# A change to a kernel

A Trainium2 kernel in raw Bass for eight cores. Each change is traced through the code before it is run; then its result is given, and at the end why.

## The inputs

From the reference program:

~~~python
D_MODEL = 2048
BATCH = 4
SEQ = 4096
DEPTH = 1
N_DIFF_HEADS = 6
HEAD_DIM = 128
V_HEAD_DIM = 2 * HEAD_DIM
ATTN_QK_WIDTH = N_DIFF_HEADS * 2 * HEAD_DIM
ATTN_V_WIDTH = N_DIFF_HEADS * V_HEAD_DIM
LAYER_INDEX = 1
LAMBDA_INIT = 0.8 - 0.6 * math.exp(-0.3 * (LAYER_INDEX - 1))
Q_BLOCK = 128
ROPE_THETA = 500000.0
ROT_DIM = HEAD_DIM // 4
N_FOURIER_GROUPS = 4
FOURIER_GROUP_DIM = 128
FOURIER_WIDTH = N_FOURIER_GROUPS * FOURIER_GROUP_DIM
Q_END = ATTN_QK_WIDTH
K_END = Q_END + ATTN_QK_WIDTH
V_END = K_END + ATTN_V_WIDTH
F_END = V_END + FOURIER_WIDTH
GA_END = F_END + D_MODEL
GF_END = GA_END + D_MODEL
IN_WIDTH = GF_END
D_FF = ((8 * D_MODEL // 3 + 255) // 256) * 256
RMS_EPS = 1e-5
kernel_name = "gated_diffattn_fnet_hybrid_block"
def setup_inputs(seed: int = 0) -> dict:
    key = jax.random.key(seed)
    ks = jax.random.split(key, 16)
    f32 = jnp.float32
    def dense(k, fan_in, fan_out):
        return jax.random.normal(k, (fan_in, fan_out), f32) * fan_in ** -0.5
    return {
        "x": jax.random.normal(ks[0], (BATCH, SEQ, D_MODEL), f32),
        "g_mix": 1.0 + 0.02 * jax.random.normal(ks[1], (D_MODEL,), f32),
        "w_in": dense(ks[2], D_MODEL, IN_WIDTH),
        "lambda_q1": 0.1 * jax.random.normal(ks[3], (HEAD_DIM,), f32),
        "lambda_k1": 0.1 * jax.random.normal(ks[4], (HEAD_DIM,), f32),
        "lambda_q2": 0.1 * jax.random.normal(ks[5], (HEAD_DIM,), f32),
        "lambda_k2": 0.1 * jax.random.normal(ks[6], (HEAD_DIM,), f32),
        "g_subln": 1.0 + 0.02 * jax.random.normal(ks[7], (V_HEAD_DIM,), f32),
        "w_attn_branch": dense(ks[8], ATTN_V_WIDTH, D_MODEL),
        "w_four_branch": dense(ks[9], FOURIER_WIDTH, D_MODEL),
        "w_out": dense(ks[10], D_MODEL, D_MODEL),
        "g_ffn": 1.0 + 0.02 * jax.random.normal(ks[11], (D_MODEL,), f32),
        "w_gate": dense(ks[12], D_MODEL, D_FF),
        "w_up": dense(ks[13], D_MODEL, D_FF),
        "w_down": dense(ks[14], D_FF, D_MODEL),
        "g_final": 1.0 + 0.02 * jax.random.normal(ks[15], (D_MODEL,), f32),
    }
~~~

## The kernel

This version passes the check below. Parts that the changes do not touch are left out, as marked.

~~~python
import contextlib
import math
import numpy as np
import ml_dtypes
import concourse.bass as bass
import concourse.mybir as mybir
from concourse.bass_utils import run_bass_kernel_spmd
F32 = mybir.dt.float32
BF16 = mybir.dt.bfloat16
AF = mybir.ActivationFunctionType
ALU = mybir.AluOpType
AX = mybir.AxisListType
D = 2048
S_FULL = 4096
T_OWN = 2048
NH = 6
# ... lines 17 to 22 left out
EPS = 1e-5
ROPE_THETA = 500000.0
K1 = 1024
BASE = 16512
# ... lines 27 to 34 left out
    def mark(self, *key):
        self.n += self.step
        self.counts[(self.name, key)] = self.n
        self.counts[(self.name, 'end')] = self.n
        return self.sem, self.step
    def when(self, *key):
        if self.final:
            return self.sem, self.counts[(self.name, key)]
        return self.sem, 1
    def end(self):
        if self.final:
            return self.sem, self.counts[(self.name, 'end')]
        return self.sem, 1
# ... lines 48 to 51 left out
    def wait_ge(self, sem, value):
        if self.met.get(sem.name, 0) < value:
            self.met[sem.name] = value
            self.eng.wait_ge(sem, value)
# ... lines 56 to 61 left out
    def take(self, name, shape, dt):
        size = (4 if dt == F32 else 2) * int(np.prod(shape[1:]))
        off = self.at
        self.at += (size + 31) // 32 * 32
        assert self.at <= self.hi, (name, self.at)
        return self.nc.alloc_sbuf_tensor_at(self.tag + name, shape, dt, offset=BASE + off)
FORM_STEPS = 41
def projection_plan():
    pair = [(2 * i, 2 * i + 1) for i in range(34)]
    qkv, gate, kv = pair[:18], pair[18:], pair[6:18]
# ... lines 72 to 89 left out
    for P, (lo, hi) in ((1, w1), (2, w2), (3, w3)):
        slots = [(i, s) for i in range(lo, hi) for s in range(4) if order[i][0] == 'u']
        for s in range(FORM_STEPS):
            at_slot.setdefault(slots[s * len(slots) // FORM_STEPS], []).append((P, s))
    uses = []
# ... lines 95 to 99 left out
    def bank(key):
# ... lines 101 to 103 left out
    for i, (kd, P, m) in enumerate(order):
# ... lines 105 to 114 left out
        else:
# ... lines 116 to 129 left out
            nxt = bool(nu) and order[nu[0]][2] != m
# ... lines 131 to 152 left out
HOP = {0: 0, 1: 1, 2: 1, 3: 0}
# ... lines 154 to 163 left out
def projection_stage(g):
    nc, sig, dsig, pb = g.nc, g.sig, g.dsig, g.pb
    entries, uses, loads, last_use = projection_plan()
# ... lines 167 to 200 left out
    copied = sig("copied")
# ... lines 202 to 204 left out
    def bank_free(use):
        key = uses[use]
        if key[0] == 'f':
            return evicted.when('f', *key[1:])
        _, i, b = key
        e = entries[i]
        if b == 1:
            return summed.when(i, 'x7')
        if b == 2:
            return summed.when(i, 'y6')
        if b == 3:
            return summed.when(i, 'r3') if e['rope'] else evicted.when(i, 'o3')
        return evicted.when(i, 'o4')
    def out_free(n):
        return stored[n % 4].when(n - 4)
    def dest(m, P):
        c0 = P * 1024
# ... lines 222 to 232 left out
    def pe(e, w):
        def form(steps):
            for P, s in steps:
# ... lines 236 to 241 left out
                for j in range(2):
                    ins = e.matmul(pb[6 + j][:], lhsT=onesb[:], rhs=sqb[s % 2][:, j * 512:(j + 1) * 512], start=s == 0, stop=s == 15, skip_group_check=True)
                ins.then_inc(*sq_sum.mark(P, s))
        def prod(u, n, b, first):
            P, i = u['P'], u['i']
            use = u['bank'][b]
# ... lines 248 to 260 left out
            for k in range(8):
                w.wait_ge(*formed.when(P, k, c))
                ins = e.matmul(pb[use % 6][:], lhsT=lhs(k), rhs=hop[HOP[P]][:, c, k, :], start=first and k == 0, stop=k == 7, skip_group_check=True)
            ins.then_inc(*product.mark(i, n))
        for u in entries:
            P, i = u['P'], u['i']
            form(u['pre'])
            if u['kind'] == 'f':
                for t in range(2):
                    for q in range(2):
                        sl = slice((t * 2 + q) * 128, (t * 2 + q + 1) * 128)
                        use = u['bank'][t][q]
                        if use >= 6:
                            w.wait_ge(*bank_free(use - 6))
                        for k in range(16):
# ... lines 276 to 279 left out
                            ins = e.matmul(pb[use % 6][:], lhsT=hop[HOP[P]][:, c, k % 8, sl], rhs=wview(wi % 6)[:, k % 4, :], start=k == 0, stop=k == 15)
# ... lines 281 to 297 left out
    def act(e, w):
        def form(steps):
            for P, s in steps:
                if s == 16:
# ... lines 302 to 304 left out
                    for j in range(2):
                        sl = slice(j * 512, (j + 1) * 512)
                        e.activation(out=acc[0][:, sl], in_=pb[6 + j][:], func=AF.Ln, scale=1.0 / D, bias=epb[:, 0:1]).then_inc(*r_act.mark('ln', P, j))
                    for j in range(2):
                        sl = slice(j * 512, (j + 1) * 512)
# ... lines 310 to 364 left out
    def dve(e, w):
# ... lines 366 to 419 left out
        def rope(src, P, j, dst, i, tag, tail):
            sl = slice(j * 512, (j + 1) * 512)
# ... lines 422 to 439 left out
        for u in entries:
# ... lines 441 to 451 left out
            nxt = u['next_w']
            w.wait_ge(*product.when(i, 4))
            w.wait_ge(*copied.when(i))
            e.tensor_tensor(out=X[:], in0=B[4][:], in1=X[:], op=ALU.add).then_inc(*summed.mark(i, 'x4'))
# ... lines 456 to 460 left out
            e.tensor_tensor(out=Y[:], in0=B[1][:], in1=X[:], op=ALU.add).then_inc(*summed.mark(i, 'y1'))
# ... lines 462 to 480 left out
            if u['rope'] or u['kind2'] == 'g':
                e.tensor_tensor(out=X[:], in0=B[1][:], in1=X[:], op=ALU.add).then_inc(*summed.mark(i, 'x7'))
# ... lines 483 to 485 left out
            else:
                if n1 >= 4:
                    w.wait_ge(*out_free(n1))
                e.tensor_tensor(out=O1[:, 0:512], in0=B[1][:], in1=X[:], op=ALU.add).then_inc(*summed.mark(i, 'x7'))
            w.wait_ge(*product.when(i, 6))
            w.wait_ge(*summed.when(i, 'y2'))
            e.tensor_tensor(out=Y[:], in0=B[2][:], in1=Y[:], op=ALU.add).then_inc(*summed.mark(i, 'y6'))
            form(u['slots'][3])
    def pool(e, w):
        issued = [0]
        def issue(k):
            for _ in range(k):
# ... lines 498 to 501 left out
                kind, q, _ = loads[n]
                if n >= 6:
                    k0, _, i0 = loads[n - 6]
# ... lines 505 to 511 left out
                else:
                    e.dma_start(out=wr[n % 6][:], in_=g.w_z[q]).then_inc(*w_in[n % 6].mark(n))
# ... lines 514 to 582 left out
                e.dma_start(out=dst, in_=src).then_inc(*stored[n % 4].mark(n))
    return pe, act, dve, pool, sp
def head_rows(i):
    r = [(2 * (i // 4), (i % 4) * 16, 0, 16), (2 * (i // 4), 64 + (i % 4) * 16, 16, 16)]
    a = i * 96
    got = 0
    while got < 96:
        z, o = (a + got) // 128, (a + got) % 128
        n = min(128 - o, 96 - got)
        r.append((2 * z + 1 if z < 3 else 6 + z - 3, o, 32 + got, n))
        got += n
    return r
# ... lines 595 to 690 stand in the diff
    c_set = sig("c_set")
    lam_exp = sig("lam_exp")
    scored = sig("scored")
    exped = sig("exped")
    ratio = sig("ratio")
    mixed = sig("mixed")
    valued = sig("valued")
    gated = sig("gated")
    gcopied = sig("gcopied")
    copied = sig("o_copied")
    sqd = sig("sqd")
# ... lines 702 to 709 stand in the diff
    PART = [(0, 1536), (1536, 3072), (3072, 4096)]
    scale = 1.0 / math.sqrt(128.0)
    gates_done = {}
    for i in range(N + 1):
        for s in range(24):
            for a in slots[i][s]:
                if a[0] == 'g' and a[2] == 15:
                    gates_done.setdefault((i, s), []).append(a[1])
    def bank_free(key):
# ... lines 719 to 726 stand in the diff
            w.wait_ge(*s.end())
        def score(T):
            n, t = T // 6, T % 6
            c, part = t // 3, t % 3
# ... lines 731 to 743 stand in the diff
                o, k = a[1], a[2]
# ... lines 745 to 792 stand in the diff
        e.activation(out=lam_s[:, 2:4], in_=lam_s[:, 0:2], func=AF.Exp, scale=1.0).then_inc(*lam_exp.mark())
        for T in range(T_ALL):
            n, t = T // 6, T % 6
            c, part = t // 3, t % 3
            lo, hi = PART[part]
# ... lines 798 to 847 stand in the diff
            if i > 0:
                w.wait_ge(*o_out.when(i - 1))
            for j in range(2):
# ... lines 851 to 857 stand in the diff
        e.tensor_tensor(out=lam_w[:, 1, :], in0=lam_in[:, 2, :], in1=lam_in[:, 3, :], op=ALU.mult).then_inc(*c_set.mark('m1'))
        w.wait_ge(*c_set.when('m1'))
        e.reduce_sum(out=lam_s[:, 0:1], in_=lam_w[:, 0, :], axis=AX.X).then_inc(*c_set.mark('l0'))
        e.reduce_sum(out=lam_s[:, 1:2], in_=lam_w[:, 1, :], axis=AX.X).then_inc(*c_set.mark('lsum'))
        w.wait_ge(*lam_exp.when())
        e.tensor_tensor(out=lam_s[:, 4:5], in0=lam_s[:, 3:4], in1=lam_s[:, 2:3], op=ALU.subtract).then_inc(*c_set.mark('ld'))
        w.wait_ge(*c_set.when('ld'))
        e.tensor_scalar(out=lam_s[:, 5:6], in0=lam_s[:, 4:5], scalar1=-LAMBDA_INIT, scalar2=None, op0=ALU.add).then_inc(*c_set.mark('lam'))
        w.wait_ge(*c_set.when('lam'))
        late = []
        for T in range(T_ALL):
            i, s = T // 24, T % 24
            if T % 6 == 0 and T > 0:
                mix(T // 6 - 1)
# ... lines 872 to 892 stand in the diff
    def pool(e, w):
# ... lines 894 to 902 stand in the diff
                if i > 0 and j == 0:
# ... lines 904 to 911 stand in the diff
                square(i - 2)
            for s in range(24):
                for o in gates_done.get((i, s), []):
                    if o % 2 == 1 and nxt < 32:
                        load_weight(nxt)
                        nxt += 1
        square(N - 1)
    def sp(e, w):
# ... lines 920 to 935 stand in the diff
                w.wait_ge(*scored.when(24 * (i - 1) - 1))
            for c in range(2):
                for (m, o, p0, n) in head_rows(2 * h + c):
                    e.dma_start(out=qh[i % 2][p0:p0 + n, c, :], in_=g.q_scr[m, o:o + n, qb * 512:(qb + 1) * 512]).then_inc(*q_in[i % 2].mark(i))
        def transpose(n):
            i, qt = n // 4, n % 4
            if i >= 2:
# ... lines 943 to 949 stand in the diff
            scr = g.ga_raw if m < 16 else g.gf_raw
            e.dma_start(out=scr[j, :, m % 16, :], in_=go[o % 2][:]).then_inc(*g_out[o % 2].mark(o))
        def store(i):
            h, qb = i // 4, i % 4
            w.wait_ge(*normed.when(i))
            e.dma_start(out=g.oT_scr[qb, :, 2 * h:2 * h + 2, :], in_=on[:]).then_inc(*o_out.mark(i))
        load_k(0)
        load_q(0)
# ... lines 958 to 966 stand in the diff
            h = i // 4
            if T % 6 == 0 and T > 0:
                transpose(T // 6 - 1)
# ... lines 970 to 988 stand in the diff
    return pe, act, dve, pool, sp
def fourier_stage(g):
    nc, sig, dsig, pb = g.nc, g.sig, g.dsig, g.pb
    s_ = Space(nc, "d_", 0, 212832)
    fsb = s_.take("f", [128, 16, 512], BF16)
    tab = [[s_.take(f"t{i}{v}", [128, 16, 512], BF16) for v in range(2)] for i in range(2)]
    cdb = s_.take("cd", [128, 4, 128], BF16)
    cdf = s_.take("cdf", [128, 4, 128], F32)
    X = [s_.take(f"x{i}", [128, 4, 512], BF16) for i in range(2)]
    a2 = [s_.take(f"a{i}", [128, 2, 512], F32) for i in range(2)]
    yst = [s_.take(f"y{i}", [128, 2, 512], BF16) for i in range(2)]
    pab = pb[0:6]
    py = pb[6:8]
    f_in = dsig("f_in")
    cd_in = dsig("cd_in")
# ... lines 1004 to 1007 left out
    half = sig("half")
# ... lines 1009 to 1013 left out
    def pe(e, w):
        for s in g.stage_c_done:
            w.wait_ge(*s.end())
        for u, (rb, q) in enumerate(units):
            for v in range(2):
                for hf in range(2):
                    n = u * 4 + v * 2 + hf
                    w.wait_ge(*f_in.end())
                    w.wait_ge(*t_in[rb][v].end())
                    if n >= 6:
                        w.wait_ge(*folded.when((n - 6) // 4, (n - 6) // 2 % 2))
                    for k in range(8):
                        kk = hf * 8 + k
                        ins = e.matmul(pab[n % 6][:], lhsT=fsb[:, kk, q * 128:(q + 1) * 128], rhs=tab[rb][v][:, kk, :], start=k == 0, stop=k == 7)
                    ins.then_inc(*pos.mark(u, v, hf))
            for im in range(2):
                w.wait_ge(*cd_cast.end())
# ... lines 1031 to 1035 left out
    def act(e, w):
        for s in g.stage_c_done:
            w.wait_ge(*s.end())
        for u, (rb, q) in enumerate(units):
            for v in range(2):
# ... lines 1041 to 1044 left out
                e.copy(out=a2[u % 2][:, v, :], in_=pab[n % 6][:]).then_inc(*half.mark(u, v))
# ... lines 1046 to 1050 left out
    def dve(e, w):
        for s in g.stage_c_done:
            w.wait_ge(*s.end())
        w.wait_ge(*cd_in.end())
        e.tensor_copy(out=cdb[:], in_=cdf[:]).then_inc(*cd_cast.mark())
        for u, (rb, q) in enumerate(units):
            for v in range(2):
                n = u * 4 + v * 2
                w.wait_ge(*pos.when(u, v, 0))
                w.wait_ge(*half.when(u, v))
# ... lines 1061 to 1066 left out
    def sp(e, w):
        for s in g.stage_c_done:
            w.wait_ge(*s.end())
        for c0 in range(0, 16, 8):
            e.dma_start(out=fsb[:, c0:c0 + 8, :], in_=g.f_scr[c0 * 128:(c0 + 8) * 128, :].rearrange("(c p) n -> p c n", p=128)).then_inc(*f_in.mark(c0))
# ... lines 1072 to 1083 left out
def channel_stage(g):
    nc, sig, dsig, pb = g.nc, g.sig, g.dsig, g.pb
# ... lines 1086 to 1114 left out
    aT = at("a", 64 * K1, [128, 44, 1024], BF16)
# ... lines 1116 to 1125 left out
    v_in = [dsig(f"e_v_in{i}") for i in range(2)]
# ... lines 1127 to 1141 left out
    copied = sig("e_copied")
# ... lines 1143 to 1146 left out
    uses = {}
    frees = []
    def plan_use(key, signal, event):
        uses[key] = len(frees)
# ... lines 1151 to 1173 left out
    def bank(key):
        return pb[uses[key] % 8]
    def bank_free(key):
        signal, event = frees[uses[key] - 8]
        return signal.when(*event)
# ... lines 1179 to 1204 left out
    def pe(e, w):
# ... lines 1206 to 1212 left out
        for dc in range(16):
            w.wait_ge(*w_ready(('af', dc)))
            W = wslot(('af', dc))
            for tb in range(4):
# ... lines 1217 to 1219 left out
                for k in range(12):
                    ins = e.matmul(bank(('a', dc, tb))[:], lhsT=W[:, k, :], rhs=on_all[:, tb, k, :], start=k == 0, stop=k == 11)
# ... lines 1222 to 1224 left out
                for k in range(4):
                    ins = e.matmul(bank(('f', dc, tb))[:], lhsT=W[:, 12 + k, :], rhs=y_all[:, tb, k, :], start=k == 0, stop=k == 3)
                ins.then_inc(*product.mark('f', dc, tb))
        for i, (p, dc, j) in enumerate(seq):
# ... lines 1229 to 1231 left out
            for k in range(16):
                w.wait_ge(*merged.when('m', k, tb))
                ins = e.matmul(bank(('o', i))[:], lhsT=wslot(('o', p, dc))[:, k, :], rhs=mT[:, tb, k, :], start=k == 0, stop=k == 15)
# ... lines 1235 to 1240 left out
        def prod(hf, ff, n, b, first):
# ... lines 1242 to 1254 left out
            for k in range(8):
                w.wait_ge(*formed.when(hf, k, c))
                ins = e.matmul(bank((hf, ff, b))[:], lhsT=lhs[:, k, :], rhs=h_ops[:, c, k, :], start=first and k == 0, stop=k == 7, skip_group_check=True)
            ins.then_inc(*product.mark(hf, ff, n))
        for hf in range(2):
# ... lines 1260 to 1270 left out
            for dc in range(16):
                for j in range(2):
                    w.wait_ge(*bank_free(('d', hf, dc, j)))
                    for ff in range(44):
                        key = ('d', hf, dc, ff // 16)
                        w.wait_ge(*w_ready(key))
                        w.wait_ge(*summed.when(hf, ff, 'a1'))
                        ins = e.matmul(bank(('d', hf, dc, j))[:], lhsT=wslot(key)[:, ff % 16, :], rhs=aT[:, ff, j * 512:(j + 1) * 512], start=ff == 0, stop=ff == 43)
# ... lines 1279 to 1340 left out
    def dve(e, w):
# ... lines 1342 to 1423 left out
        for hf in range(2):
            w.wait_ge(*formed.when(hf, 7, 5))
            combine(hf, 0, (1, 5, 2, 7, 6))
            for ff in range(44):
# ... lines 1428 to 1450 left out
                e.tensor_tensor(out=X[:], in0=B[1][:], in1=X[:], op=ALU.add).then_inc(*summed.mark(hf, ff, 'x7'))
                w.wait_ge(*product.when(hf, ff, 6))
                w.wait_ge(*summed.when(hf, ff, 'y2'))
                e.tensor_tensor(out=Y[:], in0=B[2][:], in1=Y[:], op=ALU.add).then_inc(*summed.mark(hf, ff, 'y6'))
                w.wait_ge(*silu.when(hf, ff, 'x'))
                e.tensor_tensor(out=aT[:, ff, 0:512], in0=X[:], in1=B[4][:], op=ALU.mult).then_inc(*summed.mark(hf, ff, 'a0'))
                w.wait_ge(*summed.when(hf, ff, 'y6'))
                e.tensor_tensor(out=aT[:, ff, 512:1024], in0=Z[:], in1=Y[:], op=ALU.mult).then_inc(*summed.mark(hf, ff, 'a1'))
                if hf == 1 and 2 <= ff < 34:
                    finish(ff - 2)
            for dc in range(16):
                for j in range(2):
                    w.wait_ge(*product.when('d', hf, dc, j))
                    w.wait_ge(*v_in[j].when(hf, dc))
                    dst = vb[j][:] if hf == 0 else x3T[:, dc, j * 512:(j + 1) * 512]
                    e.tensor_tensor(out=dst, in0=bank(('d', hf, dc, j))[:], in1=vb[j][:], op=ALU.add).then_inc(*down.mark(hf, dc, j))
# ... lines 1467 to 1469 left out
        for j in range(2):
            for dc in range(16):
# ... lines 1472 to 1474 left out
                e.scalar_tensor_tensor(out=x3, in0=x3, scalar=g_fin_s[:, dc:dc + 1], in1=Rb[:, 2 + j, :], op0=ALU.mult, op1=ALU.mult).then_inc(*final.mark(32 + j * 16 + dc))
    def pool(e, w):
        for s in g.stage_d_done:
            w.wait_ge(*s.end())
        for n, (src, kn, key) in enumerate(wq):
            if n >= 6:
                old = wq[n - 6][2]
                if old[0] == 'af':
                    w.wait_ge(*product.when('f', old[1], 3))
                elif old[0] == 'o':
                    w.wait_ge(*product.when('o', slot_i(old[1], old[2], 1)))
                elif old[0] == 'd':
                    w.wait_ge(*product.when('d', old[1], old[2], 1))
                else:
                    w.wait_ge(*combined.when(comb_no(old[1], old[2], 6)))
                    w.wait_ge(*product.when(old[1], old[2], 3 if old[0] == 'g' else 4))
            e.dma_start(out=wr[n % 6][:, 0:kn, :], in_=src).then_inc(*w_in[n % 6].mark(n))
    def sp(e, w):
        for s in g.stage_d_done:
            w.wait_ge(*s.end())
# ... lines 1495 to 1538 left out
        for hf in range(2):
# ... lines 1540 to 1550 left out
            for dc in range(16):
                for j in range(2):
# ... lines 1553 to 1562 left out
                    e.dma_start(out=vb[j][:], in_=g.x2_scr[dc, tb]).then_inc(*v_in[j].mark(hf, dc))
# ... lines 1564 to 1573 left out
        w.wait_ge(*fin_out[0].end())
        w.wait_ge(*fin_out[1].end())
        w.wait_ge(*last_out.end())
# ... lines 1577 to 1579 left out
def program(counts, final):
# ... lines 1581 to 1583 left out
    def din(name, shape, dt=F32):
        return nc.dram_tensor(name, shape, dt, kind="ExternalInput").ap()
    def dscr(name, shape, dt):
        return nc.dram_tensor(name, shape, dt, kind="Internal").ap()
    g.xT = din("xT", [16, 128, S_FULL])
    g.w_z = din("w_z", [68, 128, 16, 128])
    g.w_f = din("w_f", [4, 128, 4, 512])
    g.w_af = din("w_af", [16, 128, 16, 128])
    g.w_o = din("w_o", [16, 128, 16, 128])
    g.w_gu = din("w_gu", [44, 128, 32, 128])
    g.w_dn = din("w_dn", [16, 128, 44, 128])
    g.g_mix = din("g_mix", [128, 16])
    g.sgn = din("sgn", [128, 1])
    g.g_ffn = din("g_ffn", [128, 16])
    g.g_final = din("g_final", [128, 16])
    g.g_sub = din("g_sub", [128, 2])
    g.lams = din("lams", [4, 128])
    g.rope_c = din("rope_c", [128, S_FULL])
    g.rope_s = din("rope_s", [128, S_FULL])
# ... lines 1603 to 1608 stand in the diff
    g.vT_scr = dscr("vT_scr", [12, 128, S_FULL], BF16)
    g.f_scr = dscr("f_scr", [T_OWN, F_W], BF16)
    g.ga_scr = dscr("ga_scr", [2, 128, 16, 512], BF16)
    g.gf_scr = dscr("gf_scr", [2, 128, 16, 512], BF16)
    g.ga_raw = dscr("ga_raw", [2, 128, 16, 512], F32)
    g.gf_raw = dscr("gf_raw", [2, 128, 16, 512], F32)
    g.oT_scr = dscr("oT_scr", [4, 128, 12, 512], BF16)
    g.yT_scr = dscr("yT_scr", [4, 128, 4, 512], BF16)
    g.h1_scr = dscr("h1_scr", [128, 16, 2, 512], BF16)
    g.x2_scr = dscr("x2_scr", [16, 4, 128, 512], F32)
    g.x3_scr = dscr("x3_scr", [16, 2, 128, 512], F32)
    with contextlib.ExitStack() as st:
        g.ps = st.enter_context(nc.psum_tensor("ps", [128, 8, 512], F32))
        g.pb = [g.ps[:, i, :] for i in range(8)]
        g.sig = lambda name: Signal(st.enter_context(nc.semaphore("s_" + name)), name, 1, counts, final)
        g.dsig = lambda name: Signal(st.enter_context(nc.semaphore("d_" + name)), name, 16, counts, final)
# ... lines 1625 to 1627 left out
        def _(eng):
# ... lines 1629 to 1632 left out
        def _(eng):
# ... lines 1634 to 1637 left out
        def _(eng):
# ... lines 1639 to 1642 left out
        def _(eng):
# ... lines 1644 to 1647 left out
        def _(eng):
# ... lines 1649 to 1694 left out
def make_in_maps(x, g_mix, w_in, lambda_q1, lambda_k1, lambda_q2, lambda_k2, g_subln,
                 w_attn_branch, w_four_branch, w_out, g_ffn, w_gate, w_up, w_down, g_final):
    f = lambda a: np.ascontiguousarray(np.asarray(a, dtype=np.float32))
    def blk(w):
        w = f(w)
        kt, nt = w.shape[0] // 128, w.shape[1] // 128
        return np.ascontiguousarray(w.reshape(kt, 128, nt, 128).transpose(2, 1, 0, 3))
    x = f(x)
    tabs = [host_tables(0), host_tables(1)]
    common = {
        "w_z": blk(f(w_in)[:, z_columns()]),
        "w_f": np.ascontiguousarray(f(w_in)[:, 4608:5120].reshape(4, 4, 128, 512).transpose(0, 2, 1, 3)),
        "w_af": np.concatenate([blk(w_attn_branch), blk(w_four_branch)], 2),
        "w_o": blk(w_out), "w_gu": np.concatenate([blk(w_gate), blk(w_up)], 2), "w_dn": blk(w_down),
# ... lines 1709 to 1714 stand in the diff
    for c in range(8):
        b, half = c // 2, c % 2
        pos, sg, rope_c, rope_s, dft_c, dft_s, dft_cd = tabs[half]
        m = dict(common)
        m.update({"xT": np.ascontiguousarray(x[b][pos].T).reshape(16, 128, S_FULL), "rope_c": rope_c, "rope_s": rope_s, "dft_c": dft_c, "dft_s": dft_s,
                  "dft_cd": dft_cd, "sgn": np.full((128, 1), sg, np.float32)})
        in_maps.append(m)
    return in_maps
_NC_CACHE = {}
def kernel(**inputs):
    in_maps = make_in_maps(**inputs)
    if 'nc' not in _NC_CACHE:
        _NC_CACHE['nc'] = build_nc()
    nc = _NC_CACHE['nc']
    res = run_bass_kernel_spmd(nc, in_maps, core_ids=list(range(8)))
    outp = np.empty((4, S_FULL, D), np.float32)
    for c in range(8):
        b, half = c // 2, c % 2
        outp[b, 2 * own_order() + half] = res.results[c]["out"].reshape(D, T_OWN).T
    return outp
~~~

## The check

Each version is built for the chip and then run in the instruction-level simulator with its race detector on. The run must end, and the outputs must be finite and agree with the reference within bounds. A version can fail by a data race, a semaphore race, a deadlock, NaN or inf, wrong values, a read of memory that it has not written, or a refusal by the build. The simulator fills memory that was never written with NaN and refuses most reads of bytes that still belong to an earlier tile.

## Change 1, to the kernel above

~~~diff
--- before.py
+++ after.py
@@ -595,96 +595,65 @@
 def attention_plan():
     n_items = 24
     want = [6] + [2] * 23
-    for i in range(9):
-        want[1 + (i * 23) // 9] += 1
+    for x in range(8):
+        want[1 + (x * 23) // 8] += 1
     rest = 64 - sum(want)
     gate = 0
-    side = 0
+    slots = [[[] for _ in range(24)] for _ in range(n_items + 1)]
     uses = []
-    slots = [[[] for _ in range(24)] for _ in range(n_items + 1)]
-    gate_at = {}
-    gate_bank = {}
-    ss_bank = {}
-    val_bank = {}
-    def use(key):
-        uses.append(key)
-        return len(uses) - 1
     def spread(i, lo, hi, atoms):
         for x, atom in enumerate(atoms):
             slots[i][lo + x * (hi - lo) // len(atoms)].append(atom)
-    last = [None, None]
-    before = {}
-    def take(bank, key):
-        before[key] = last[bank]
-        last[bank] = key
     for i in range(n_items + 1):
-        outs = []
         count = want[i] if i < n_items else rest
-        for _ in range(count):
-            outs.append(gate)
-            gate += 1
-        atoms = []
-        for x, o in enumerate(outs):
-            bank = (side + (x + 1) // 2) % 2 if x < 3 and i > 0 else (side + x) % 2
-            gate_bank[o] = bank
-            half = [('g', o, k) for k in range(16)]
-            if x == 0 and i >= 2:
-                take(bank, ('g', o))
-                ss_bank[i - 2] = 1 - side
-                take(1 - side, ('s', i - 2))
-                atoms += half[:8] + [('s', i - 2)] + half[8:]
-            else:
-                take(bank, ('g', o))
-                atoms += half
-            gate_at[o] = (i, None)
-        if i == 0:
-            spread(i, 0, 24, atoms)
-            side = 0
-        else:
-            spread(i, 0, 10, atoms)
-            nb = (1 - side) if len(outs) == 3 else side
-            val_bank[i - 1] = (nb, 1 - nb)
-            take(nb, ('v', i - 1, 0))
-            take(1 - nb, ('v', i - 1, 1))
-            spread(i, 10, 24, [('v', i - 1, x // 32, x % 32) for x in range(64)])
-            side = nb
-    ss_bank[n_items - 1] = side
-    take(side, ('s', n_items - 1))
-    return slots, gate_bank, ss_bank, val_bank, before
+        lead = 24 if i == 0 else 9 if count == 2 else 10
+        outs = list(range(gate, gate + count))
+        gate += count
+        uses += [('g', o) for o in outs]
+        spread(i, 0, lead, [('g', o, k) for o in outs for k in range(16)])
+        if i > 0:
+            uses += [('v', i - 1, 0), ('v', i - 1, 1)]
+            spread(i, lead, 24, [('v', i - 1, x // 32, x % 32) for x in range(64)])
+    bank = {key: x % 2 for x, key in enumerate(uses)}
+    before = {key: uses[x - 2] if x >= 2 else None for x, key in enumerate(uses)}
+    return slots, bank, before
 def attention_stage(g):
     nc, sig, dsig, pb = g.nc, g.sig, g.dsig, g.pb
-    slots, gate_bank, ss_bank, val_bank, before = attention_plan()
+    slots, side, before = attention_plan()
     s_ = Space(nc, "c_", 0, 212832)
-    kT = [s_.take(f"k{i}", [128, S_FULL], BF16) for i in range(3)]
-    vh = s_.take("v", [128, 32, 256], BF16)
+    kT = [s_.take(f"k{i}", [128, S_FULL], BF16) for i in range(4)]
+    vh = [s_.take(f"v{j}", [128, 32, 128], BF16) for j in range(2)]
     qh = [s_.take(f"q{i}", [128, 2, 512], BF16) for i in range(2)]
     p1 = [s_.take(f"pa{i}", [128, S_FULL], BF16) for i in range(3)]
     p2 = s_.take("pb", [128, S_FULL], BF16)
     aT = [s_.take(f"at{i}", [128, 32, 512], BF16) for i in range(2)]
     h1 = s_.take("h1", [128, 16, 2, 512], BF16)
-    gw = [s_.take(f"gw{i}", [128, 16, 128], BF16) for i in range(4)]
+    gw = [s_.take(f"gw{i}", [128, 16, 128], BF16) for i in range(2)]
     go = [s_.take(f"go{i}", [128, 512], F32) for i in range(2)]
     oo = s_.take("oo", [128, 2, 512], F32)
     sq = s_.take("sq", [128, 2, 512], BF16)
     rstd = s_.take("rstd", [128, 512], F32)
     on = s_.take("on", [128, 2, 512], BF16)
     ones = s_.take("ones", [128, 128], BF16)
+    dg = [s_.take(f"dg{i}", [128, 4, 128], BF16) for i in range(3)]
+    eye = s_.take("eye", [128, 128], F32)
     sums = [s_.take(f"sm{i}", [128, 2, 4], F32) for i in range(2)]
     small = [s_.take(f"ss{i}", [128, 8], F32) for i in range(2)]
-    lam_in = nc.alloc_sbuf_tensor_at("c_lam", [128, 4, 128], F32, offset=BASE + 60 * K1)
-    lam_w = nc.alloc_sbuf_tensor_at("c_lamw", [128, 2, 128], F32, offset=BASE + 62 * K1)
+    lam_in = nc.alloc_sbuf_tensor_at("c_lam", [128, 4, 128], F32, offset=BASE + 70 * K1)
+    lam_w = nc.alloc_sbuf_tensor_at("c_lamw", [128, 2, 128], F32, offset=BASE + 72 * K1)
     lam_s = s_.take("lams", [128, 8], F32)
     gsb = s_.take("gs", [128, 2], F32)
     gss = s_.take("gss", [128, 2], F32)
-    epsb = s_.take("eps", [128, 1], F32)
     score_bank = [g.ps[:, 0:3, :].rearrange("p a b -> p (a b)"), g.ps[:, 3:6, :].rearrange("p a b -> p (a b)")]
     wb = [pb[6], pb[7]]
-    k_in = [dsig(f"k_in{i}") for i in range(3)]
-    v_in = dsig("v_in")
+    ssb = pb[2]
+    SS_SLOT = 8
+    k_in = [dsig(f"k_in{i}") for i in range(4)]
+    v_in = [dsig(f"v_in{j}") for j in range(2)]
     q_in = [dsig(f"q_in{i}") for i in range(2)]
-    tr = [dsig(f"tr{i}") for i in range(3)]
+    tr = [[dsig(f"tr{i}{x}") for x in range(2)] for i in range(3)]
     h1_in = dsig("h1_in")
-    gw_in = [dsig(f"gw_in{i}") for i in range(4)]
+    gw_in = [dsig(f"gw_in{i}") for i in range(2)]
     g_out = [dsig(f"g_out{i}") for i in range(2)]
     o_out = dsig("o_out")
     c_in = dsig("c_in")
@@ -702,8 +671,9 @@
     ss_mm = sig("ss_mm")
     inv = sig("inv")
     normed = sig("normed")
+    diag = sig("diag")
     g.stage_c_done = [c_set, lam_exp, scored, exped, ratio, mixed, valued, gated, gcopied, copied, sqd, ss_mm, inv,
-                      normed, v_in, h1_in, o_out, c_in] + k_in + q_in + tr + gw_in + g_out
+                      normed, diag, h1_in, o_out, c_in] + k_in + q_in + v_in + tr[0] + tr[1] + tr[2] + gw_in + g_out
     N = 24
     G = 4 * N
     T_ALL = 6 * G
@@ -719,8 +689,6 @@
         old = before[key]
         if old[0] == 'g':
             return gcopied.when(old[1])
-        if old[0] == 's':
-            return inv.when('ln', old[1])
         return copied.when(old[1], old[2])
     def pe(e, w):
         for s in g.stage_a_done:
@@ -731,13 +699,15 @@
             i, qt = n // 4, n % 4
             mm = 2 * (i // 4) + c
             if part == 0:
-                w.wait_ge(*k_in[mm % 3].when(mm))
+                w.wait_ge(*k_in[mm % 4].when(mm))
                 w.wait_ge(*q_in[i % 2].when(i))
             if T >= 2:
                 w.wait_ge(*exped.when(T - 2))
+            if T >= 48 and T % 24 == SS_SLOT + 2:
+                w.wait_ge(*inv.when('ln', T // 24 - 2))
             lo, hi = PART[part]
             for x in range(lo, hi, 512):
-                ins = e.matmul(score_bank[T % 2][:, x - lo:x - lo + 512], lhsT=qh[i % 2][:, c, qt * 128:(qt + 1) * 128], rhs=kT[mm % 3][:, x:x + 512], start=True, stop=True)
+                ins = e.matmul(score_bank[T % 2][:, x - lo:x - lo + 512], lhsT=qh[i % 2][:, c, qt * 128:(qt + 1) * 128], rhs=kT[mm % 4][:, x:x + 512], start=True, stop=True)
             ins.then_inc(*scored.mark(T))
         def atom(a):
             if a[0] == 'g':
@@ -745,48 +715,55 @@
                 m, j = o // 2, o % 2
                 if k == 0:
                     w.wait_ge(*h1_in.end())
-                    w.wait_ge(*gw_in[m % 4].when(m))
+                    w.wait_ge(*gw_in[m % 2].when(m))
                     if before[('g', o)] is not None:
                         w.wait_ge(*bank_free(('g', o)))
-                ins = e.matmul(wb[gate_bank[o]][:], lhsT=gw[m % 4][:, k, :], rhs=h1[:, k, j, :], start=k == 0, stop=k == 15, skip_group_check=True)
+                ins = e.matmul(wb[side[('g', o)]][:], lhsT=gw[m % 2][:, k, :], rhs=h1[:, k, j, :], start=k == 0, stop=k == 15, skip_group_check=True)
                 if k == 15:
                     ins.then_inc(*gated.mark(o))
-            elif a[0] == 'v':
+            else:
                 i, j, kt = a[1], a[2], a[3]
                 if kt == 0:
-                    w.wait_ge(*v_in.when(i // 4))
+                    w.wait_ge(*v_in[j].when(i // 4))
+                    w.wait_ge(*bank_free(('v', i, j)))
+                if j == 0 and kt % 16 == 0:
                     for qt in range(4):
-                        w.wait_ge(*tr[(4 * i + qt) % 3].when(4 * i + qt))
-                    w.wait_ge(*bank_free(('v', i, j)))
-                ins = e.matmul(wb[val_bank[i][j]][:], lhsT=vh[:, kt, j * 128:(j + 1) * 128], rhs=aT[i % 2][:, kt, :], start=kt == 0, stop=kt == 31, skip_group_check=True)
+                        w.wait_ge(*tr[(4 * i + qt) % 3][kt // 16].when(4 * i + qt))
+                ins = e.matmul(wb[side[('v', i, j)]][:], lhsT=vh[j][:, kt, :], rhs=aT[i % 2][:, kt, :], start=kt == 0, stop=kt == 31, skip_group_check=True)
                 if kt == 31:
                     ins.then_inc(*valued.mark(i, j))
-            else:
-                i = a[1]
-                bank = wb[ss_bank[i]]
-                w.wait_ge(*sqd.when(i))
-                w.wait_ge(*bank_free(('s', i)))
-                e.matmul(bank[:], lhsT=ones[:], rhs=sq[:, 0, :], start=True, stop=False, skip_group_check=True)
-                e.matmul(bank[:], lhsT=ones[:], rhs=sq[:, 1, :], start=False, stop=True, skip_group_check=True).then_inc(*ss_mm.mark(i))
+        def sum_squares(i):
+            w.wait_ge(*sqd.when(i))
+            w.wait_ge(*diag.when(4 * i + 3))
+            e.matmul(ssb[:], lhsT=ones[:], rhs=sq[:, 0, :], start=True, stop=False, skip_group_check=True)
+            e.matmul(ssb[:], lhsT=ones[:], rhs=sq[:, 1, :], start=False, stop=False, skip_group_check=True)
+            e.matmul(ssb[:], lhsT=ones[:], rhs=dg[i % 3][:].rearrange("p a b -> p (a b)"), start=False, stop=True, skip_group_check=True).then_inc(*ss_mm.mark(i))
         w.wait_ge(*c_set.when('ones'))
         score(0)
         for T in range(T_ALL):
             if T + 1 < T_ALL:
                 score(T + 1)
+            if T + 1 >= 48 and (T + 1) % 24 == SS_SLOT:
+                sum_squares((T + 1) // 24 - 2)
             for a in slots[T // 24][T % 24]:
                 atom(a)
+        w.wait_ge(*exped.end())
         for s in range(24):
+            if s == SS_SLOT:
+                sum_squares(N - 2)
             for a in slots[N][s]:
                 atom(a)
-        atom(('s', N - 1))
+        w.wait_ge(*inv.when('ln', N - 2))
+        sum_squares(N - 1)
     def act(e, w):
         for s in g.stage_a_done:
             w.wait_ge(*s.end())
-        def invert(i):
+        def log_of_sum(i):
             w.wait_ge(*ss_mm.when(i))
             if i > 0:
                 w.wait_ge(*normed.when(i - 1))
-            e.activation(out=rstd[:], in_=wb[ss_bank[i]][:], func=AF.Ln, scale=1.0 / 256.0, bias=epsb[:, 0:1]).then_inc(*inv.mark('ln', i))
+            e.activation(out=rstd[:], in_=ssb[:], func=AF.Ln, scale=1.0 / 256.0).then_inc(*inv.mark('ln', i))
+        def rstd_of_log(i):
             w.wait_ge(*inv.when('ln', i))
             e.activation(out=rstd[:], in_=rstd[:], func=AF.Exp, scale=-0.5).then_inc(*inv.mark('exp', i))
         w.wait_ge(*c_set.when('lsum'))
@@ -798,50 +775,56 @@
             w.wait_ge(*scored.when(T))
             if c == 0 and part == 0:
                 if n >= 3:
-                    w.wait_ge(*tr[n % 3].when(n - 3))
+                    for x in range(2):
+                        w.wait_ge(*tr[n % 3][x].when(n - 3))
                 if n >= 2:
-                    w.wait_ge(*ratio.when('c', n - 2))
+                    w.wait_ge(*diag.when(n - 2))
             if c == 1 and part < 2 and n >= 1:
                 w.wait_ge(*mixed.when(n - 1, part))
             if c == 1 and part == 0 and n == 0:
                 w.wait_ge(*c_set.when('lam'))
             dst = p1[n % 3] if c == 0 else p2
             e.activation(out=dst[:, lo:hi], in_=score_bank[T % 2][:, 0:hi - lo], func=AF.Exp, scale=scale, accum_out=sums[n % 2][:, c, part:part + 1]).then_inc(*exped.mark(T))
-            if T // 24 >= 2 and T % 24 == 3:
-                invert(T // 24 - 2)
-        invert(N - 2)
-        invert(N - 1)
+            if T >= 48 and T % 24 == SS_SLOT:
+                log_of_sum(T // 24 - 2)
+            if T >= 48 and T % 24 == SS_SLOT + 1:
+                rstd_of_log(T // 24 - 2)
+        for i in range(N - 2, N):
+            log_of_sum(i)
+            rstd_of_log(i)
     def dve(e, w):
         for s in g.stage_a_done:
             w.wait_ge(*s.end())
         def mix(n):
             sm, sl = sums[n % 2], small[n % 2]
+            i, qt = n // 4, n % 4
             w.wait_ge(*exped.when(6 * n + 5))
             if n >= 2:
-                w.wait_ge(*mixed.when(n - 2, 1))
+                w.wait_ge(*diag.when(n - 2))
             e.reduce_sum(out=sl[:, 0:2], in_=sm[:, :, 0:3], axis=AX.X).then_inc(*ratio.mark('s', n))
             w.wait_ge(*ratio.when('s', n))
-            e.reciprocal(out=sl[:, 2:4], in_=sl[:, 0:2]).then_inc(*ratio.mark('i', n))
+            e.reciprocal(out=sl[:, 2:3], in_=sl[:, 1:2]).then_inc(*ratio.mark('i', n))
             w.wait_ge(*ratio.when('i', n))
-            e.tensor_scalar(out=sl[:, 4:5], in0=sl[:, 3:4], scalar1=lam_s[:, 5:6], scalar2=None, op0=ALU.mult).then_inc(*ratio.mark('c', n))
+            e.tensor_scalar(out=sl[:, 4:5], in0=sl[:, 0:1], scalar1=sl[:, 2:3], scalar2=lam_s[:, 5:6], op0=ALU.mult, op1=ALU.mult).then_inc(*ratio.mark('c', n))
             w.wait_ge(*ratio.when('c', n))
             for x in range(2):
                 sl_ = slice(x * 2048, (x + 1) * 2048)
-                e.tensor_scalar(out=p2[:, sl_], in0=p2[:, sl_], scalar1=sl[:, 4:5], scalar2=None, op0=ALU.mult).then_inc(*ratio.mark('p', n, x))
-            for x in range(2):
-                sl_ = slice(x * 2048, (x + 1) * 2048)
-                w.wait_ge(*ratio.when('p', n, x))
-                e.scalar_tensor_tensor(out=p1[n % 3][:, sl_], in0=p1[n % 3][:, sl_], scalar=sl[:, 2:3], in1=p2[:, sl_], op0=ALU.mult, op1=ALU.add).then_inc(*mixed.mark(n, x))
+                e.scalar_tensor_tensor(out=p1[n % 3][:, sl_], in0=p2[:, sl_], scalar=sl[:, 4:5], in1=p1[n % 3][:, sl_], op0=ALU.mult, op1=ALU.add).then_inc(*mixed.mark(n, x))
+                if x == 0 and qt == 3 and i >= 1:
+                    copy_out(i - 1, 1)
+            if i >= 3:
+                w.wait_ge(*ss_mm.when(i - 3))
+            e.tensor_scalar(out=dg[i % 3][:, qt, :], in0=eye[:], scalar1=sl[:, 0:1], scalar2=sl[:, 0:1], op0=ALU.mult, op1=ALU.mult).then_inc(*diag.mark(n))
         def copy_gate(o):
             w.wait_ge(*gated.when(o))
             if o >= 2:
                 w.wait_ge(*g_out[o % 2].when(o - 2))
-            e.tensor_copy(out=go[o % 2][:], in_=wb[gate_bank[o]][:]).then_inc(*gcopied.mark(o))
+            e.tensor_copy(out=go[o % 2][:], in_=wb[side[('g', o)]][:]).then_inc(*gcopied.mark(o))
         def copy_out(i, j):
             w.wait_ge(*valued.when(i, j))
             if i > 0:
                 w.wait_ge(*normed.when(i - 1))
-            e.tensor_copy(out=oo[:, j, :], in_=wb[val_bank[i][j]][:]).then_inc(*copied.mark(i, j))
+            e.tensor_copy(out=oo[:, j, :], in_=wb[side[('v', i, j)]][:]).then_inc(*copied.mark(i, j))
         def normalise(i):
             w.wait_ge(*inv.when('exp', i))
             w.wait_ge(*copied.when(i, 1))
@@ -851,7 +834,6 @@
                 ins = e.scalar_tensor_tensor(out=on[:, j, :], in0=oo[:, j, :], scalar=gss[:, j:j + 1], in1=rstd[:], op0=ALU.mult, op1=ALU.mult)
             ins.then_inc(*normed.mark(i))
         e.memset(ones[:], 1.0).then_inc(*c_set.mark('ones'))
-        e.memset(epsb[:], EPS).then_inc(*c_set.mark('eps'))
         w.wait_ge(*c_in.end())
         e.tensor_scalar(out=gss[:], in0=gsb[:], scalar1=1.0 - LAMBDA_INIT, scalar2=None, op0=ALU.mult).then_inc(*c_set.mark('gss'))
         e.tensor_tensor(out=lam_w[:, 0, :], in0=lam_in[:, 0, :], in1=lam_in[:, 1, :], op=ALU.mult).then_inc(*c_set.mark('m0'))
@@ -872,21 +854,18 @@
             for o in late:
                 copy_gate(o)
             late = gates_done.get((i, s), [])
-            if i >= 1 and s == 18:
+            if i >= 1 and s == 17:
                 copy_out(i - 1, 0)
-            if i >= 2 and s == 0:
-                copy_out(i - 2, 1)
-            if i >= 2 and s == 5:
+            if i >= 2 and s == 11:
                 normalise(i - 2)
         mix(G - 1)
-        copy_out(N - 2, 1)
         for s in range(24):
             for o in late:
                 copy_gate(o)
             late = gates_done.get((N, s), [])
-            if s == 4:
+            if s == 11:
                 normalise(N - 2)
-            if s == 18:
+            if s == 17:
                 copy_out(N - 1, 0)
         copy_out(N - 1, 1)
         normalise(N - 1)
@@ -894,9 +873,9 @@
         for s in g.stage_a_done:
             w.wait_ge(*s.end())
         def load_weight(m):
-            if m >= 4:
-                w.wait_ge(*gated.when(2 * (m - 4) + 1))
-            e.dma_start(out=gw[m % 4][:], in_=g.w_z[36 + m]).then_inc(*gw_in[m % 4].mark(m))
+            if m >= 2:
+                w.wait_ge(*gated.when(2 * (m - 2) + 1))
+            e.dma_start(out=gw[m % 2][:], in_=g.w_z[36 + m]).then_inc(*gw_in[m % 2].mark(m))
         def square(i):
             for j in range(2):
                 w.wait_ge(*copied.when(i, j))
@@ -904,8 +883,8 @@
                     w.wait_ge(*ss_mm.when(i - 1))
                 ins = e.tensor_tensor(out=sq[:, j, :], in0=oo[:, j, :], in1=oo[:, j, :], op=ALU.mult)
             ins.then_inc(*sqd.mark(i))
-        nxt = 4
-        for m in range(4):
+        nxt = 2
+        for m in range(2):
             load_weight(m)
         for i in range(N + 1):
             if i >= 2:
@@ -920,16 +899,16 @@
         for s in g.stage_a_done:
             w.wait_ge(*s.end())
         def load_k(mm):
-            if mm >= 3:
-                o = mm - 3
+            if mm >= 4:
+                o = mm - 4
                 w.wait_ge(*scored.when(6 * (16 * (o // 2) + 15) + 3 * (o % 2) + 2))
             for (m, o, p0, n) in head_rows(mm):
-                e.dma_start(out=kT[mm % 3][p0:p0 + n, :], in_=g.k_scr[m, o:o + n, :]).then_inc(*k_in[mm % 3].mark(mm))
-        def load_v(h):
+                e.dma_start(out=kT[mm % 4][p0:p0 + n, :], in_=g.k_scr[m, o:o + n, :]).then_inc(*k_in[mm % 4].mark(mm))
+        def load_v(h, j):
             if h > 0:
-                w.wait_ge(*valued.when(4 * h - 1, 1))
+                w.wait_ge(*valued.when(4 * h - 1, j))
             for c0 in range(0, 32, 8):
-                e.dma_start_transpose(out=vh[:, c0:c0 + 8, :], in_=g.vT_scr[2 * h:2 * h + 2, :, c0 * 128:(c0 + 8) * 128].rearrange("a p n -> (a p) n")).then_inc(*v_in.mark(h))
+                e.dma_start_transpose(out=vh[j][:, c0:c0 + 8, :], in_=g.vT_scr[2 * h + j, :, c0 * 128:(c0 + 8) * 128]).then_inc(*v_in[j].mark(h))
         def load_q(i):
             h, qb = i // 4, i % 4
             if i >= 2:
@@ -943,7 +922,7 @@
                 w.wait_ge(*valued.when(i - 2, 1))
             for x in range(2):
                 w.wait_ge(*mixed.when(n, x))
-                e.dma_start_transpose(out=aT[i % 2][:, x * 16:(x + 1) * 16, qt * 128:(qt + 1) * 128], in_=p1[n % 3][:, x * 2048:(x + 1) * 2048]).then_inc(*tr[n % 3].mark(n))
+                e.dma_start_transpose(out=aT[i % 2][:, x * 16:(x + 1) * 16, qt * 128:(qt + 1) * 128], in_=p1[n % 3][:, x * 2048:(x + 1) * 2048]).then_inc(*tr[n % 3][x].mark(n))
         def store_gate(o):
             m, j = o // 2, o % 2
             w.wait_ge(*gcopied.when(o))
@@ -958,9 +937,11 @@
         load_k(1)
         e.dma_start(out=lam_in[:].rearrange("p a b -> p (a b)"), in_=bass.AP(g.lams.tensor, 0, [[0, 128], [1, 512]])).then_inc(*c_in.mark(0))
         e.dma_start(out=gsb[:], in_=g.g_sub).then_inc(*c_in.mark(1))
+        e.dma_start(out=eye[:], in_=g.eye).then_inc(*c_in.mark(2))
         for k0 in range(0, 16, 4):
             e.dma_start(out=h1[:, k0:k0 + 4, :, :], in_=g.h1_scr[:, k0:k0 + 4, :, :]).then_inc(*h1_in.mark(k0))
-        load_v(0)
+        load_v(0, 0)
+        load_v(0, 1)
         load_q(1)
         for T in range(T_ALL):
             i, s = T // 24, T % 24
@@ -970,19 +951,22 @@
                 n = T // 6
                 if n % 16 == 1 and h < NH - 1:
                     load_k(2 * h + 2)
-                if n % 16 == 15 and h < NH - 1:
+                if n % 16 == 5 and h < NH - 1:
                     load_k(2 * h + 3)
                 if n % 4 == 1 and i >= 1 and i + 1 < N:
                     load_q(i + 1)
+            if i >= 4 and i % 4 == 0 and s == 18:
+                load_v(h, 0)
+            if i >= 4 and i % 4 == 1 and s == 0:
+                load_v(h, 1)
             for o in gates_done.get((i, s - 2), []) if s >= 2 else gates_done.get((i - 1, s + 22), []):
                 store_gate(o)
-            if i >= 2 and s == 6:
+            if i >= 2 and s == 13:
                 store(i - 2)
-            if i >= 4 and i % 4 == 1 and s == 0:
-                load_v(h)
         transpose(G - 1)
-        store(N - 2)
         for s in range(24):
+            if s == 13:
+                store(N - 2)
             for o in gates_done.get((N, s), []):
                 store_gate(o)
         store(N - 1)
@@ -1603,6 +1587,7 @@
     g.dft_c = din("dft_c", [T_OWN, 1024], BF16)
     g.dft_s = din("dft_s", [T_OWN, 1024], BF16)
     g.dft_cd = din("dft_cd", [128, 4, 128])
+    g.eye = din("eye", [128, 128])
     g.out = nc.dram_tensor("out", [16, 128, T_OWN], F32, kind="ExternalOutput").ap()
     g.q_scr = dscr("q_scr", [12, 128, T_OWN], BF16)
     g.k_scr = dscr("k_scr", [12, 128, S_FULL], BF16)
@@ -1709,6 +1694,7 @@
         "g_mix": np.ascontiguousarray(f(g_mix).reshape(16, 128).T),
         "g_ffn": np.ascontiguousarray(f(g_ffn).reshape(16, 128).T), "g_final": np.ascontiguousarray(f(g_final).reshape(16, 128).T),
         "g_sub": np.ascontiguousarray(f(g_subln).reshape(2, 128).T),
+        "eye": np.ascontiguousarray(np.eye(128, dtype=np.float32) * np.float32(256.0 * EPS)),
         "lams": np.ascontiguousarray(np.stack([f(lambda_q1), f(lambda_k1), f(lambda_q2), f(lambda_k2)], 0)),
     }
     in_maps = []
~~~

### Trace

1. Hunks in order.
   - `attention_plan`: 8 extra gates instead of 9, `lead` slots, one `uses` list; banks 6/7 alternate and `before` is two uses back. The 's' atom is gone.
   - Buffers: `kT` 3→4, `vh` split in two, `gw` 4→2, new `dg[3]` and `eye`, `epsb` removed, `lam_in`/`lam_w` moved to 70/72 KiB, `ssb = pb[2]`. Semaphores: `tr` becomes 3×2, `v_in` two, `k_in` four, `gw_in` two, new `diag`.
   - PE: `sum_squares` in bank 2 at slot 8, with a third matmul over `dg`.
   - ACT: Ln and Exp at slots 8 and 9. `diag` replaces `ratio 'c'`.
   - DVE: unnormalised mix, `diag` write, `copy_out(i-1,1)` inside `mix`, normalise at slot 11.
   - Pool: two weight slots. SP: four K slots, split V loads, moved stores.
   - Program and host: input `eye`.

2. Plan. `want` sums to 6+46+8 = 60, so `rest` = 4 and 64 gates exist. Item 0 spreads 96 atoms at x//4, so gates end at slots 3, 7, ..., 23. A count of 2 ends at slots 4 and 8, and v starts at 9. A count of 3 ends at 3, 6, 9, and v starts at 10. The last item ends its gates at 2, 4, 7, 9. v(i,0) ends at slot 16 either way.

3. SBUF sum, bytes: kT 32768, vh 16384 (49152), qh 4096 (53248), p1 24576 (77824), p2 8192 (86016), aT 65536 (151552), h1 32768 (184320), gw 8192 (192512), go 4096, oo 4096 (200704), sq, rstd, on 2048 each (206848), ones 256 (207104), dg 3072 (210176), eye 512 (210688), sums and small 128, lams, gs and gss 96: 210912, under 212832.

4. Do the lambda scratch tiles hit something live? `p1[2]` spans 69632 to 77824; `lam_in` is 71680–73728 and `lam_w` 73728–74752. `p1[2]` is first written at n=2, and ACT starts with `w.wait_ge(*c_set.when('lsum'))`, which follows every read of both. No live overlap.

5. Is bank 2 free at slot 8? T=56: t = 56%6 = 2, part 2, T even, so the score spans 1024 columns in banks 0 and 1. The previous bank 2 user is T=54 (part 0); `score(56)` waits `exped.when(54)` before `sum_squares(0)` is issued. The next is T=58 (part 1), with `T % 24 == SS_SLOT + 2` waiting `inv.when('ln', 0)`. T=57 is odd, in banks 3–5. In the tail `exped.end()` guards N-2, and `inv.when('ln', N - 2)` guards N-1. ACT's exp of T=56 reads `0:hi - lo`, 1024 columns, so it stays off bank 2. Accumulation: `start=True` clears that bank, then two matmuls add.

6. Arithmetic. `sl[0]`=S1, `sl[1]`=S2, and `sl[4]` = S1·(1/S2)·(−λ). The mix gives p1 + sl[4]·p2, which is S1 times the old value. The eps term: `ones` summed over partitions of `dg` gives 256·EPS·S1[q]² in column qt·128+q, the column order of `aT`. Ln with scale 1/256 therefore yields S1²(mean+eps), and `rstd` cancels S1. S1 is a few thousand for such inputs, so the fp32 values are comfortable and bf16 error stays relative. `lam_s[:, 5:6]` is −λ by its two printed lines.

7. Operand legality: two pointer scalars in the ratio and `diag` ops are all F32, meeting the Trainium skill's page on VectorE, which demands one shared dtype. All tensor inputs start at partition 0. `dg` is bf16 against bf16 `ones`. The Ln without bias takes the form the passing Exp has. `eye` arrives under `c_in.mark(2)`, before DVE's `c_in.end()`; the host fills it in `common`.

8. Does dropping `mixed.when(n - 2, 1)` and `ratio.when('c', n - 2)` open a hazard? `diag(n-2)` is issued after both STT ops and after DVE waited `ratio 'c'`. The Trainium skill's page on PSUM calls VectorE's queue strict FIFO, with the next op held until the pipe empties on the VectorE page; so the old readers of `sl[4]` and `sums` have finished when `diag(n-2)` counts. `sl[0]`'s last reader is `diag` itself. p2's overwrite keeps `mixed.when(n - 1, part)`: part 0 writes 0–1536 inside the first half; part 1 reaches 3072 and waits the second.

9. `dg[i % 3]` reuse: `if i >= 3: w.wait_ge(*ss_mm.when(i - 3))`. For i=3 that is `ss_mm(0)`, issued in item 2 at slot 8, before mix(12) in item 3 at slot 6. Readers wait `diag.when(4 * i + 3)`.

10. Can `copy_out(i-1,1)` inside `mix(4i+3)` deadlock? It runs at DVE item i+1 slot 0 and waits `valued(i-1,1)`, whose atom ends PE item i slot 23. PE reaches it after `score(24(i+1))`, needing only `exped(24(i+1)-2)` and transposes of item i-1. `normed(i-2)` came at item i slot 11. No cycle.

11. The chain for item i, mid-run: copied(i-2,1) at DVE slot 0, Pool `square(i-2)`, PE `sum_squares` at slot 8, ACT Ln slot 8 and Exp slot 9, DVE normalise slot 11, SP store slot 13. Could Pool hold up PE? Its earlier `load_weight(nxt)` waits the very gate just finished: o=1 loads m=2, waiting `gated(1)`. Later loads of item i follow the square, which needs no PE work of item i. `score(9)` needs only `exped(7)`, so ACT's slot-8 wait does not block PE.

12. Banks 6 and 7: gate a of item i+2 waits copied(i,0) (slot 17 earlier) and gate b waits copied(i,1) (DVE slot 0). With three gates, c waits gcopied(a), copied at slot 4 against c's start at 6. v(i,0) and v(i,1) wait the last two gates; b at slot 8 is copied at 9, far before v(i,1) at 16. Adjacent uses alternate banks, so DVE drains one while PE fills the other.

13. Transposes: v(i,0) waits `tr[...][0]` at kt 0 and `[1]` at kt 16; v(i,1) follows both on PE. `tr[n%3][x]` has one DMA in flight, since ACT waits both halves of n-3 before refilling p1. All transposes go out on SP, one stream.

14. V and K loads. `load_v(h,0)` at item 4h slot 18 waits `valued(4h-1,0)`, finished at PE slot 16; first reader is item 4h+1, slot 9. `load_v(h,1)` at item 4h+1 slot 0 waits `valued(4h-1,1)`, ended at slot 23. Source [128,1024] into [128,8,128] has the shape pattern of the p1 transposes. `load_k(2h+3)` at n%16==5 replaces mm 2h−1, whose last score belongs to head h−1.

15. Tail. DVE: mix(G-1) copies (N-2,1); gate copies end by slot 10, normalise(N-2) at 11. SP stores gates at 2, 4, 7, 9 before the slot-13 store, so `g_out` waits are met. PE `sum_squares(N-1)` needs sqd(N-1), from `copy_out(N-1,1)` after normed(N-2). ACT loops N-2, N-1 in that order. All end.

16. Removed names: 'eps', 'p', `ss_bank`, `gate_bank` and `val_bank` have no remaining printed reader. The semaphore count grows by four; left-out lines prevent forming the total. No fault remains. The riskiest access is PE writing `pb[2]` among score groups, closed by `exped.when(T - 2)` before it and `inv.when('ln', T // 24 - 2)` after it. The forecast is a pass.

Verdict before the run: it passes the check (chance of passing: 88 in 100).

### Result

The version passed the check. It also gave the right result on a Trainium2 chip.

## Why change 1 passed

A near version deadlocked:

~~~text
DeadlockException: Deadlock detected!
simulate(): machine quiescent with 5 timeline(s) still parked — deadlock:
  Core 0: DVE waits for SP, SP waits for DVE.
  Core 0: DVE is stuck at I-30364 (EventSemaphore, just before kernel.py:822): d_g_out0 (Sem146) is 480 and must be >= 496. SP I-37361 (DMACopy, kernel.py:930) would add 16, but comes 3 instructions after I-37358, where SP is stuck; 1 more instruction would add to it.
[cut]
~~~

From that version to this one:

~~~diff
--- before.py
+++ after.py
@@ -965,6 +965,7 @@
                 store(i - 2)
         transpose(G - 1)
-        store(N - 2)
         for s in range(24):
+            if s == 13:
+                store(N - 2)
             for o in gates_done.get((N, s), []):
                 store_gate(o)
~~~

The most fragile place is the tail of `sp(e, w)`. `store(N - 2)` begins with `w.wait_ge(*normed.when(i))`. With N = 24, `normed(22)` now comes at tail slot 11 on DVE, after all four tail gate copies (slots 3, 5, 8, 10). Each copy waits `g_out[o % 2].when(o - 2)`, so copying gate 62 needs gate 60 stored first.

The near version put `store(N - 2)` ahead of the tail loop. DVE stopped with `d_g_out0` at 480, needing 496. That is 30 of 31 marks, so the store of gate 60 is missing. The message places that DMA three instructions after the point where SP is stuck: the two instructions between are `store(N - 2)`'s DMA and the wait on gate 60's copy, so SP waits for `normed(22)` while DVE waits for gate 60.

Here `if s == 13:` holds the store until the gate stores at slots 2, 4, 7 and 9 are issued. The rule comes from the code: SP issues in program order, so a wait must not stand ahead of a store its own producer needs.

In the starting kernel the early `store(N - 2)` was safe. `normalise(N - 2)` ran at slot 4, after only gate 61's copy, which needs gate 59, stored in the main loop.

The trace in hindsight. The forecast was right; step 15 decided it.
Step 8: "the next op held until the pipe empties" omits the VectorE page's warnings: a next op that is not held starts earlier, and DRAIN is no visibility fence. The code orders `sl[4]` itself: `exped.when(6 * n + 5)` follows ACT's wait on `mixed.when(n - 1, part)`.
Step 10: "needing only `exped(24(i+1)-2)` and transposes"; step 11: "needs only exped(7)". Both scores are part 0 and also wait `k_in` and `q_in`.
Step 14: "item 4h+1, slot 9" is slot 10 in items 9 and 21, which have three gates.
Step 6's "a few thousand" was an estimate. Step 16 left the semaphore total to unprinted lines; the build accepted it. The chip run shows the values held there.

To carry over. When a producer is moved later in a tail loop, check each in-order queue that waits for it: nothing queued behind that wait may be what the producer's own earlier instructions need.
